# A change to a kernel

A Trainium2 kernel in Tile. Each change is traced through the code before it is run; then its result is given, and at the end why.

## The inputs

From the reference program:

~~~python
D_MODEL = 1024
BATCH = 1
SEQ = 1024
DEPTH = 1
GRID_W = 64
CTX_LEN = 256
N_DIR = 2
S5_WIDTH = 1024
S5_GROUP = 16
S5_GROUPS = S5_WIDTH // S5_GROUP
S5_STATE = 64
S5_DT_MIN = 1e-3
S5_DT_MAX = 1e-1
RWKV_WIDTH = 1024
RWKV_HEAD = 64
RWKV_HEADS = RWKV_WIDTH // RWKV_HEAD
LORA_W = 64
LORA_A = 64
LORA_G = 128
RWKV_COLS = 3 * RWKV_WIDTH + LORA_W + LORA_A + LORA_G
RWKV_SPLITS = (RWKV_WIDTH, 2 * RWKV_WIDTH, 3 * RWKV_WIDTH, 3 * RWKV_WIDTH + LORA_W, 3 * RWKV_WIDTH + LORA_W + LORA_A)
N_IN = S5_WIDTH + RWKV_COLS + 2 * D_MODEL
D_FF = 2816
RMS_EPS = 1e-6
LNX_EPS = 64e-5
kernel_name = "hybrid_s5_rwkv7_convffn_prefix_dit"
_first_inputs = setup_inputs
_narrow_inputs = setup_inputs
~~~

The reference program's inputs, by name, type and shape:

~~~text
x: float32 [1, 1024, 1024]
c: float32 [1, 1024]
ctx: float32 [1, 256, 1024]
c_ctx: float32 [1024]
w_mod: float32 [1, 1024, 6144]
b_mod: float32 [1, 6144]
norm1_g: float32 [1, 1024]
norm2_g: float32 [1, 1024]
w_in: float32 [1, 1024, 6400]
s5_a_re: float32 [1, 2, 64, 64]
s5_a_im: float32 [1, 2, 64, 64]
s5_log_dt: float32 [1, 2, 64]
s5_b_re: float32 [1, 2, 64, 64, 16]
s5_b_im: float32 [1, 2, 64, 64, 16]
s5_c_re: float32 [1, 2, 64, 16, 64]
s5_c_im: float32 [1, 2, 64, 16, 64]
s5_d: float32 [1, 1024]
s5_glu_w: float32 [1, 1024, 2048]
rwkv_mu: float32 [1, 3328]
rwkv_w0: float32 [1, 2, 1024]
rwkv_w_up: float32 [1, 2, 64, 1024]
rwkv_a0: float32 [1, 2, 1024]
rwkv_a_up: float32 [1, 2, 64, 1024]
rwkv_g_up: float32 [1, 128, 1024]
rwkv_k_k: float32 [1, 1024]
rwkv_k_a: float32 [1, 1024]
rwkv_r_k: float32 [1, 2, 16, 64]
rwkv_lnx_g: float32 [1, 1024]
rwkv_lnx_b: float32 [1, 1024]
rwkv_w_out: float32 [1, 1024, 1024]
w_out: float32 [1, 1024, 1024]
ffn_w_up: float32 [1, 1024, 5632]
ffn_conv_w: float32 [1, 3, 5632]
ffn_conv_b: float32 [1, 5632]
ffn_w_down: float32 [1, 2816, 1024]
final_norm_g: float32 [1024]
~~~

## The kernel

This version passes the check below. Parts that the changes do not touch are left out, as marked.

~~~python
import heapq
import math
from contextlib import ExitStack
import numpy as np
import concourse.bass as bass
import concourse.tile as tile
from concourse import mybir
FT = mybir.dt.float32
FR = mybir.dt.float32r
I32 = mybir.dt.int32
AF = mybir.ActivationFunctionType
OP = mybir.AluOpType
# ... lines 13 to 16 left out
CTX = 256
LAT = 1024
T = CTX + LAT
# ... lines 20 to 22 left out
OFF = {}
for _n, _c in (("n1", 8), ("n2", 8), ("fin", 8), ("bmod", 48), ("mu", 26), ("w0", 16), ("a0", 16), ("kk", 8),
               ("ka", 8), ("rk", 16), ("lg", 8), ("lb", 8), ("cw", 132), ("cb", 44), ("c", 8), ("cc", 8)):
    OFF[_n] = _o
    _o += _c
NPAR = _o
class Env:
    pass
def pool(E, st, name, bufs=1, space=None, side=None):
    kw = {"space": space} if space is not None else {}
    if side:
        kw["side"] = side
    if space != MS.DRAM:
        kw["reuse_waits"] = "tile"
    return st.enter_context(E.tc.tile_pool(name=name, bufs=bufs, **kw))
def constants(E):
    nc, p = E.nc, E.const
    E.par_t = p.tile([128, NPAR], FT, name="par_t")
    nc.sync.dma_start(E.par_t, E.I["par"])
    E.par = lambda n, i: E.par_t[:, OFF[n] + i:OFF[n] + i + 1]
    E.ident = p.tile([128, 128], FT, name="ident")
    E.jp = p.tile([128, 128], FT, name="jp")
    nc.gpsimd.iota(E.jp, pattern=[[1, 128]], base=0, channel_multiplier=-1, allow_small_or_imprecise_dtypes=True)
    nc.vector.tensor_scalar(E.ident, E.jp, 0.0, None, op0=OP.is_equal)
    E.ones = p.tile([128, 128], FT, name="ones")
    nc.vector.memset(E.ones, 1.0)
    E.bones = p.tile([128, 128], FT, name="bones")
# ... lines 50 to 52 left out
    E.center = p.tile([128, 128], FT, name="center")
    nc.vector.scalar_tensor_tensor(E.center, E.bones, -1.0 / 64, E.ident, op0=OP.mult, op1=OP.add)
    E.omu = p.tile([128, 26], FT, name="omu")
    nc.vector.tensor_scalar(E.omu, E.par_t[:, OFF["mu"]:OFF["mu"] + 26], -1.0, 1.0, op0=OP.mult, op1=OP.add)
    E.half = p.tile([128, 48], FT, name="half")
    nc.vector.tensor_scalar(E.half[:, 0:32], E.par_t[:, OFF["w0"]:OFF["w0"] + 32], 0.5, None, op0=OP.mult)
    nc.vector.tensor_scalar(E.half[:, 32:48], E.par_t[:, OFF["rk"]:OFF["rk"] + 16], 0.5, None, op0=OP.mult)
    E.ka2 = p.tile([128, 8], FT, name="ka2")
    nc.vector.tensor_scalar(E.ka2, E.par_t[:, OFF["ka"]:OFF["ka"] + 8], -1.0, 2.0, op0=OP.mult, op1=OP.add)
    E.eps = p.tile([128, 5], FT, name="eps")
# ... lines 63 to 66 left out
    E.cond = E.const.tile([128, 8, 2], FT, name="cond")
    nc.scalar.activation(E.cond[:, :, 0], E.par_t[:, OFF["c"]:OFF["c"] + 8], AF.Silu)
    nc.scalar.activation(E.cond[:, :, 1], E.par_t[:, OFF["cc"]:OFF["cc"] + 8], AF.Silu)
    E.mod = E.const.tile([128, 48, 2], FT, name="mod")
def mod_set(E, wp, ps, s, nb=4):
    nc = E.nc
    pm = ps.tile([128, 512], FT, tag=E.dtag, name="pm")
    ms = wp.tile([128, 512], FT, tag="ms", name="ms", bufs=1)
    for q in range(4):
        for kh in (0, 4):
            w = wp.tile([128, 4, 512], FT, tag="wm", name="wm", bufs=nb)
            nc.sync.dma_start(w, E.I["wmod"][4 * s + q, :, kh:kh + 4])
            for k in range(4):
                nc.tensor.matmul(pm[32 * q:32 * q + 2, :], E.cond[:, kh + k, :], w[:, k, :], start=kh + k == 0,
                                 stop=kh + k == 7, tile_position=(0, 32 * q))
        nc.scalar.activation(ms[32 * q:32 * q + 2, :], pm[32 * q:32 * q + 2, :], AF.Copy)
    for q in range(4):
        pt = ps.tile([128, 4, 2], FT, tag=E.dtag, name="pmt")
        for i in range(4):
            nc.tensor.matmul(pt[:, i, :], ms[32 * q:32 * q + 2, 128 * i:128 * i + 128],
                             E.ident[32 * q:32 * q + 2, 32 * q:32 * q + 2], start=True, stop=True,
                             tile_position=(32 * q, 0))
        m0 = 16 * s + 4 * q
        bm = E.par_t[:, OFF["bmod"] + m0:OFF["bmod"] + m0 + 4]
        nc.vector.tensor_add(E.mod[:, m0:m0 + 4, :], pt, bm[:, :, None].to_broadcast([128, 4, 2]))
def inv_rms(E, wp, ps, x, n, out):
    nc = E.nc
    for t0 in range(0, n, 512):
        m = min(512, n - t0)
        pss = ps.tile([128, 512], FT, tag=E.dtag, name="pss")
        for k in range(8):
            sq = wp.tile([128, 512], FT, tag="sq", name="sq")
# ... lines 99 to 101 left out
def rsqrt(E, wp, src, out, scale, eps, lo=None, w=512):
    nc = E.nc
    m = src.shape[-1]
    v = wp.tile([128, w], FT, tag="sq", name="rs_v")[:, :m]
    y = wp.tile([128, w], FT, tag="rs_y", name="rs_y", bufs=1)[:, :m]
    if lo is None:
        nc.vector.tensor_scalar(v, src, scale, eps, op0=OP.mult, op1=OP.add)
    else:
        nc.vector.tensor_scalar(v, src, lo, None, op0=OP.max)
# ... lines 111 to 115 left out
def load_w(E, wp, src, n=1024):
# ... lines 117 to 125 left out
def dense(E, wp, ps, src, rhs, chunks, evac, nk=8):
    nc = E.nc
    hi, lo = load_w(E, wp, src)
    for t0, n in chunks:
# ... lines 130 to 137 left out
def stage_norm(E, hp, spc):
    nc = E.nc
    E.hh = hp.tile([128, 8, T], FR, name="hh")
    E.hl = hp.tile([128, 8, T], FR, name="hl")
    with ExitStack() as st:
        xp = pool(E, st, "xp")
        wp = pool(E, st, "wp0", 2)
        ps = E.ps
# ... lines 146 to 149 left out
        rs = xp.tile([128, T], FT, name="rs")
# ... lines 151 to 157 left out
        for t0, n in CH_ALL:
# ... lines 159 to 161 left out
        for t0, n in CH_ALL:
            c = slice(t0, t0 + n)
            for k in range(8):
                for i, (a, b) in ((1, (0, CTX)), (0, (CTX, T))):
                    a, b = max(a, t0), min(b, t0 + n)
                    if a < b:
                        nc.scalar.activation(x[:, k, a:b], x[:, k, a:b], AF.Identity, scale=g[:, k, i:i + 1],
                                             bias=E.mod[:, k, i:i + 1])
# ... lines 170 to 193 left out
    nc.vector.scalar_tensor_tensor(out, t, 1.0, q.bitcast(FT), op0=OP.add, op1=OP.mult)
def cmul(E, p, ar, ai, br, bi, cr, ci, shape, tag, neg_i=False):
# ... lines 196 to 207 left out
def s5_tables(E, sp, st):
# ... lines 209 to 214 left out
    for d in range(2):
        src = E.I["s5dt"][d:d + 1, :]
# ... lines 217 to 236 left out
    nc.scalar.activation(sh, th, AF.Sin, scale=0.5)
# ... lines 238 to 267 left out
    E.pin = sp.tile([128, 2, 8, G], FT, name="s5_pin")
    E.pout = sp.tile([128, 2, 8, G], FT, name="s5_pout")
# ... lines 270 to 282 left out
    E.s5dd = sp.tile([16, G], FT, name="s5_d")
# ... lines 284 to 296 left out
def s5_pow(E, sp, pw, x, g0, neg_i=False):
    sh = [128, 4, 8, 16]
    pv = [pw[:, r, :, g0:g0 + 4].rearrange("p s g -> p g s")[:, :, :, None].to_broadcast(sh) for r in range(2)]
    xv = [x[:, r][:, :, None, :].to_broadcast(sh) for r in range(2)]
    tr = sp.tile(sh, FT, tag="s5tr", name="s5tr")
# ... lines 302 to 304 left out
def s5_in(E, sp, ps, q):
    nc = E.nc
    S = sp.tile([128, 2, 16, 160], FT, tag="s5S", name="s5S", bufs=2)
    for i4 in range(4):
# ... lines 309 to 312 left out
        tr, ti = s5_pow(E, sp, E.pin, bb, g0)
        bt = sp.tile([128, 4, 2, 128], FT, tag="s5H", name="s5bt", bufs=3)
        for gp in range(2):
            pb = ps.tile([128, 2, 2, 128], FT, tag="ch", name="s5pb")
# ... lines 317 to 330 left out
def s5_scan(E, sp, S, q):
    nc = E.nc
    B = S.rearrange("p r g (k j) -> p r g k j", j=8)
# ... lines 334 to 354 left out
    E.cd = E.dram.tile([16, 128, 3, 512], FT, name="s5cd")
# ... lines 356 to 386 left out
def s5_out(E, sp, ps, S, q):
    nc = E.nc
    for i4 in range(4):
        g0 = 16 * q + 4 * i4
        M = sp.tile([128, 4, 128], FT, tag="s5tt", name="s5M")
# ... lines 392 to 400 left out
        py = ps.tile([128, 4, 128], FT, tag="ch", name="s5py")
# ... lines 402 to 414 left out
        nc.scalar.activation(t, t, AF.Tanh, scale=math.sqrt(2.0 / math.pi))
# ... lines 416 to 420 left out
def shift_lerp(E, m, raw, xs, lat_only):
    nc = E.nc
    def add(pa, pb, out, src):
        nc.vector.scalar_tensor_tensor(out, src, E.par_t[pa:pb, OFF["mu"] + m:OFF["mu"] + m + 1], out,
                                       op0=OP.mult, op1=OP.add)
    cuts = [0, 832, 1664, 2496, 3328]
    for qi in range(4):
        pa, pb = max(cuts[qi] - 128 * m, 0), min(cuts[qi + 1] - 128 * m, 128)
# ... lines 429 to 447 left out
def stage_a(E):
    nc = E.nc
    with ExitStack() as st:
# ... lines 451 to 454 left out
        ps = E.ps
# ... lines 456 to 459 left out
        E.u_load = u_load
# ... lines 461 to 476 left out
        def k_job(j):
# ... lines 478 to 480 left out
            rs = wp.tile([128, 320], FT, tag="kkr", name="kkr", bufs=1)
            for t0, n in [(i, 320) for i in range(0, T, 320)]:
                sq = wp.tile([128, 320], FT, tag="sq", name="sqk")
# ... lines 484 to 492 left out
        S = s5_in(E, sp, ps, 0)
        for q in range(4):
# ... lines 495 to 500 left out
            S = nxt
# ... lines 502 to 507 left out
        for j in range(8):
# ... lines 509 to 512 left out
            for i in range(0, 10, 4):
                pv = ps.tile([128, 4, 128], FT, tag="pz", name="pvt")
# ... lines 515 to 519 left out
            for c in (slice(0, CTX), slice(CTX, T)):
                src, dst = (E.vT_d[j, d, c].rearrange("t (h c) -> h t c", h=2) for d in range(2))
# ... lines 522 to 526 left out
    E.mask = p.tile([128, 64], FT, name="mask")
    for h in range(2):
        o = slice(64 * h, 64 * h + 64)
        nc.vector.tensor_scalar(E.mask[o], E.jp[o, o], 0.0, None, op0=OP.is_ge)
    E.m65 = p.tile([128, 4 * 65], FT, name="m65")
# ... lines 532 to 535 left out
OWN = (slice(0, 64), slice(64, 128))
# ... lines 537 to 546 left out
        self.eng, self.cost, self.emit = eng, cost, emit
        self.deps = [x for x in deps if x is not None]
        self.succ, self.due, self.take, self.give, self.ready = [], 1e9, None, None, 0.0
        self.cols, self.fill, self.tag, self.key = 0.0, None, None, False
LAG = {"p": 0.27, "a": 0.22, "v": 0.22, "g": 0.25, "s": 2.2, None: 0.0}
LX, LS = 0.0, 0.0
class Plan:
# ... lines 554 to 556 left out
    def add(self, eng, cost, deps, emit=None, take=None, give=None):
        n = Node(eng, cost * (PEF if eng == "p" else 1.0), deps, emit)
        n.take, n.give = take, give
        self.nodes.append(n)
        return n
    def order(self):
# ... lines 563 to 572 left out
        first = [n.due for n in nodes]
# ... lines 574 to 589 left out
        wait = {e: [] for e in LAG}
# ... lines 591 to 602 left out
        def arrive(n):
            heapq.heappush(wait[n.eng], (n.ready, seq[id(n)], n))
# ... lines 605 to 619 left out
        while True:
# ... lines 621 to 625 left out
            done = True
            while hot and hot[0][0] < now - 3.4:
                total -= hot.pop(0)[1]
            for e in heaps:
                w, h = wait[e], heaps[e]
# ... lines 631 to 635 left out
                if w:
                    nxt = min(nxt, w[0][0])
                    done = False
                if h or (e == "p" and fills):
                    done = False
# ... lines 641 to 695 left out
        self.plan, self.tile, self.users = plan, tile, []
    def renew(self):
        n = self.plan.add(None, 0.0, self.users)
        self.users = []
        return n
def prep_nodes(E, g, c0, d, k):
    nc, j, pl = E.nc, g.j, E.plan
# ... lines 703 to 707 left out
    t0 = 64 * c0
    if d == 1 and lat:
        t0 = CTX + T - t0 - n
    ts = slice(t0, t0 + n)
    bs = slice(t0 - CTX, t0 - CTX + n)
    o_ = (lambda t: t) if d == 0 else (lambda t: t[:, ::-1])
    blk = g.B[c0]
    lane = E.lanes[k % LANES]
    own = lane.renew()
    gates = [own, blk.gate, g.Lgate[bi], g.PCgate, g.wlload, E.wload]
    kk, kx, r, ta, P, PI, BK = (lane.tile[x] for x in ("kk", "kx", "r", "ta", "P", "PI", "BK"))
    Q, BT, L = blk.Q[:, d], blk.BT[:, d], batch(g.L[bi], bi)[:, d, i0:i0 + 4]
    RB = blk.RB[:, d] if lat else None
    use = []
    def op(eng, cost, deps, emit, **kw):
        x = pl.add(eng, cost, deps, emit, **kw)
        use.append(x)
        x.tag = (g.idx, c0, d)
        return x
    def dma(dst, src):
        return op("s", 0.5, [own], lambda: nc.sync.dma_start(dst, src))
    lkk, lkx = dma(kk, E.kk_d[j, :, ts]), dma(kx, E.k_d[j, :, ts])
    lr = dma(r, E.r_d[j, :, bs]) if lat else None
    ms = op("g", 0.1, [own], lambda: nc.gpsimd.memset(P[:, :, 0:1], 0.0))
    zn = op("p", 0.88, gates, None, take="F")
    zn.cols = 2048
# ... lines 734 to 736 left out
    zn.emit = z
    th = []
    for half in range(2):
        b = 16 * half + 8 * d + j
        def tanh(half=half, b=b):
            src = o_(E.ps(zn)[:, n * half:n * half + n])
            nc.scalar.activation(ta if half else P[:, :, 1:65], src if half else v3(src), AF.Tanh,
                                 bias=E.half[:, b:b + 1], scale=0.5)
        th.append(op("a", 0.36, [zn, ms], tanh, give=zn))
# ... lines 746 to 749 left out
    epi = op("a", 0.4, [scan], lambda: nc.scalar.activation(PI, P[:, :, 1:65], AF.Exp, scale=KAP,
                                                             bias=E.eps[:, 2:3]))
    ep = op("a", 0.31, [epi], lambda: nc.scalar.activation(P, P, AF.Exp, scale=-KAP))
    pc = op("g", 0.1, [ep], lambda: nc.gpsimd.tensor_copy(g.PC.tile[:, d, c0:c0 + nb], P[:, :, 64]))
    q = [op("v", 0.34, [ep, lkk], lambda o=OWN[e], e=e: nc.vector.scalar_tensor_tensor(
        Q[o, e, :, 0:64], v3(o_(kk))[o], -1.0, P[o, :, 0:64], op0=OP.mult, op1=OP.mult)) for e in range(2)]
    t1 = op("v", 0.34, [th[1]] + q, lambda: nc.vector.scalar_tensor_tensor(kk, o_(ta), 1.0, kk, op0=OP.add,
                                                                           op1=OP.mult))
    tid = op("g", 0.54, [t1], lambda: nc.gpsimd.tensor_scalar(ta, ta, E.par("ka", j), E.ka2[:, j:j + 1], op0=OP.mult,
                                                              op1=OP.add))
    tk = op("v", 0.34, [tid, lkx], lambda: nc.vector.tensor_mul(ta, ta, o_(kx)))
    bk = [op("v", 0.34, [t1, epi], lambda o=OWN[e], e=e: nc.vector.tensor_mul(
        BK[o, :, 128 * e:128 * e + 64], v3(o_(kk))[o], PI[o])) for e in range(2)]
    bkk = op("v", 0.34, [tk, epi], lambda: nc.vector.tensor_mul(BK[:, :, 64:128], v3(ta), PI))
    rq = []
    if lat:
        rq = [op("v", 0.34, [ep, lr], lambda o=OWN[e], e=e: nc.vector.tensor_mul(
            Q[o, e, :, 64:128], v3(o_(r))[o], P[o, :, 1:65])) for e in range(2)]
# ... lines 768 to 774 stand in the diff
        nc.gpsimd.affine_select(x, x, pattern=[[0, 4]] + [[1, 2]] * lat + [[1, 64]], compare_op=OP.is_gt, fill=0.0, base=0,
                                channel_multiplier=-1)
    mq, mrb = [], []
    for e in range(2):
        o, x = OWN[e], OWN[1 - e]
        sc = []
        for h in range(2):
            deps = [bk[e], bkk, q[e]] + (rq[e:e + 1] if lat else []) + sc
            w = op("p", (0.42 if lat else 0.22), deps, None, take=None if h else "F")
            sc.append(w)
            def mm(h=h, e=e, o=o, first=sc[0]):
                pt = E.ps(first).rearrange("p (q t) -> p q t", t=128)
                for i in (2 * h, 2 * h + 1):
                    nc.tensor.matmul(pt[:, i, 0:nn], BK[o, i, 64 * e:64 * e + 128], Q[o, e, i, 0:nn], start=True,
                                     stop=True)
            w.emit, w.cols = mm, 4 * nn
        pt = lambda f=sc[0]: E.ps(f).rearrange("p (q t) -> p q t", t=128)
        lev = op("a", 0.27, [sc[1]], lambda o=o, pt=pt: nc.scalar.activation(L[o], pt()[o, :, 0:64], AF.Copy),
                 give=sc[0])
        g.Lnodes[bi].append(lev)
        lev.key = True
        g.L[bi].users.append(lev)
        dst = Q[x, e, :, 0:nn]
        cp = op("a", 0.48 if lat else 0.27, [sc[1]], lambda x=x, dst=dst, pt=pt: nc.scalar.activation(
            dst, pt()[x, :, 0:nn], AF.Copy), give=sc[0])
        mq.append(op("g", 0.64 if lat else 0.38, [cp], lambda dst=dst: mask(dst)))
        if lat:
            mrb.append(op("v", 0.34, [sc[1]], lambda o=o, pt=pt: nc.vector.tensor_mul(
                RB[o], pt()[o, :, 64:128], E.mask[o, None, :].to_broadcast([64, 4, 64])), give=sc[0]))
    bt = []
    for e in range(2):
        pb = op("p", 0.22, [bk[e], bkk, blk.gate], None, take="F")
        def tr(pb=pb, e=e, o=OWN[e]):
            pt = E.ps(pb)[:, 0:256].rearrange("p (i t) -> p i t", t=64)
            for i in range(nb):
                nc.tensor.transpose(pt[:, i], BK[o, i, 64 * e:64 * e + 128], E.ident[o, o])
        pb.emit = tr
        bt.append(op("a", 0.27, [pb], lambda pb=pb, e=e: nc.scalar.activation(
            BT[:, :, e, :], E.ps(pb)[:, 0:256].rearrange("p (i t) -> p i t", t=64), AF.Copy), give=pb))
    lane.users += use
    g.wlusers += use[:12]
    g.PC.users.append(pc)
    blk.users += q + rq + mq + mrb + bt
    blk.x[d] = q + rq + mq
    blk.y[d], blk.bt[d], blk.pc[d] = mrb, bt, pc
def inverse_nodes(E, g, bi):
    nc, pl = E.nc, E.plan
    nb = BATCHES[bi][1]
    m = 2 * nb
    L, S, M = g.L[bi], E.inv, E.mrg
# ... lines 825 to 833 left out
    sq = lambda t, o, m0, m1, c0, c1: t[o].rearrange("l (m w) -> l m w", w=16)[:, m0:m1, c0:c1]
    gate, mgate, txg = S.renew(), M.renew(), g.TXgate[bi]
    use = []
    def op(eng, cost, deps, emit, **kw):
        x = pl.add(eng, cost, deps, emit, **kw)
        use.append(x)
        x.cols = 40
        return x
    st = [op("s", 0.5, g.Lnodes[bi], lambda h=h, s=s, ln=ln: nc.sync.dma_start(
        LD[ln].rearrange("c s t -> s c t"), Lf[s:s + 32, 0:m, 32 * h:32 * h + 32])) for h, s, ln in grp]
    last = [op("s", 0.5, st + [gate], lambda o=o, b=b: nc.sync.dma_start(
        sq(LN, o, 0, 16, 0, 16), LD[0:4 * m, b, b])) for o, b in half]
    al = slice(0, 64 + 4 * m)
    for s in range(14, -1, -1):
        lo, hi = s + 1, 16
        k = hi - lo
        last = [op("v", 0.07 + k * k / 960.0, last, lambda lo=lo, hi=hi, k=k, s=s: nc.vector.tensor_tensor(
            out=PR[al, :k * k].rearrange("l (c m) -> l c m", c=k), in0=sq(TN, al, lo, hi, lo, hi).rearrange("l m c -> l c m"),
            in1=LN[al, None, 16 * s + lo:16 * s + hi].to_broadcast([64 + 4 * m, k, k]), op=OP.mult))]
        last = [op("v", 0.07 + k * k / 960.0, last, lambda lo=lo, hi=hi, k=k, s=s: nc.vector.tensor_reduce(
# ... lines 854 to 859 left out
    use = []
    at = [op("s", 0.5, sa + [mgate], lambda s=s, ln=ln: nc.sync.dma_start(AT[s:s + 32, 0:m], AD[ln].rearrange("c s t -> s c t")))
          for h, s, ln in grp]
    tb = [op("s", 0.5, sn + [mgate], lambda s=s, ln=ln: nc.sync.dma_start(
        TB[s:s + 16, 0:m], TD[ln, 16:32, :].rearrange("c s t -> s c t"))) for h, s, ln in grp]
    tx = [op("s", 0.5, sn + [txg], lambda h=h, s=s, ln=ln: nc.sync.dma_start(
        Tf[s:s + 32, 0:m, 32 * h:32 * h + 32], TD[ln].rearrange("c s t -> s c t"))) for h, s, ln in grp]
    def merge(deps, cost, width, mm, cut=8, n=m, c00=0):
# ... lines 868 to 877 left out
    def mm1(pz, i, c):
        for h, s, ln in grp:
            r = slice(s, s + 16)
            nc.tensor.matmul(pz[r, i, :], Lf[r, c, 32 * h + 16:32 * h + 32], AT[r, c, 0:16], start=True, stop=True,
                             tile_position=(s, s))
# ... lines 883 to 886 left out
    def mm3(pz, i, c):
        for h, s, ln in grp[0:2]:
            r = slice(s, s + 16)
            nc.tensor.matmul(pz[s:s + 32, i, :], TB[r, c, :], ZT[r, c, 0:16], start=True, stop=True,
                             tile_position=(s, s))
    cost16 = 0.06 + m / 75.0
    f, w, pz = merge(at, 0.08, 16, mm1)
    z1 = [op("a", cost16, [w], lambda s=s, pz=pz: nc.scalar.activation(ZT[s:s + 16, 0:m, 0:16], pz()[s:s + 16], AF.Copy),
             give=f) for h, s, ln in grp]
# ... lines 896 to 901 left out
    g.tx[bi] = [None, None]
# ... lines 903 to 916 left out
        g.tx[bi][d] = [op("a", 0.32, [w], lambda s=s, pz=pz, cs=cs: nc.scalar.activation(
            Tf[s:s + 32, cs, 32:64], pz()[s:s + 32], AF.Copy), give=f) for s in (0, 64)]
# ... lines 919 to 921 left out
def chain_nodes(E, g):
    nc, pl, j = E.nc, E.plan, g.j
    ED = [(e, d) for d in range(2) for e in range(2)]
    at = lambda i: (g.B[i // 4 * 4], i % 4)
    due = lambda i: (20 * g.idx + i + 1) * PERIOD / 20
    def values(c0):
        B, t0 = g.B[c0], 64 * c0
        sl, gate = E.SV.next()
        B.SV, B.SVgate, B.SVslot = sl.tile, gate, sl
        for d in range(2):
            for e in range(2):
                src = E.vT_d[j, d, t0:t0 + 256, 64 * e:64 * e + 64].rearrange("(i t) c -> t i c", t=64)
# ... lines 934 to 937 left out
    zero = pl.add("v", 0.3, [g.B[0].SVgate], lambda SV=g.B[0].SV: [nc.vector.memset(SV[OWN[e], :, e, 0, :], 0.0)
# ... lines 939 to 941 left out
    def step(i):
        lat, end = i >= 4, i == NCH - 1
        bi = BATCH(i)
        B, s = at(i)
        TX, si = g.TX[bi], i - BATCHES[bi][0]
        Q, SV, BT = B.Q, B.SV, B.BT
        RB = B.RB if lat else None
        use = []
        def op(eng, cost, deps, emit, **kw):
            x = pl.add(eng, cost, deps, emit, **kw)
            use.append(x)
            return x
        ex, sp, nx, eu = [], [], [None, None], []
        for d in range(2):
            sl = E.X[d][(20 * g.idx + i) % 2]
            X = sl.tile
# ... lines 958 to 966 left out
        y1 = None
        if lat:
            y1 = op("p", 0.26, state[0] + state[1] + B.x[0] + B.x[1], None, take="Y")
            def m1(n=y1):
# ... lines 971 to 975 left out
            y1.emit, y1.cols = m1, 512
        if not end:
            for d in range(2):
                sl = E.SP[d][(20 * g.idx + i) % 2]
                w = sl.renew()
                sp.append([op("a", 0.24, state[d] + [B.pc[d], w], lambda d=d, e=e, sl=sl: nc.scalar.activation(
                    sl.tile[OWN[e]], SV[OWN[e], d, e, s, :], AF.Copy, scale=g.PC.tile[OWN[e], d, i:i + 1]))
                    for e in range(2)])
                sl.users += sp[d]
        for d in range(2):
            X = E.X[d][(20 * g.idx + i) % 2]
            u = op("p", 0.14, [ex[d]] + g.tx[bi][d], None)
# ... lines 988 to 991 left out
            u.emit, u.cols = mu, 128
            X.users.append(u)
            TX.users.append(u)
            r = []
            for e in range(2):
                if d == 0:
                    r.append(op("v", 0.135, [u, nx[d], y1] + (sp[d] if sp else []), lambda d=d, e=e, u=u: nc.vector.tensor_copy(
                        SV[OWN[e], d, e, s, :], E.ps(u)[OWN[e], 0:64])))
                else:
                    r.append(op("a", 0.105, [u, nx[d], y1] + (sp[d] if sp else []), lambda d=d, e=e, u=u: nc.scalar.activation(
                        SV[OWN[e], d, e, s, :], E.ps(u)[OWN[e], 0:64], AF.Copy)))
            eu.append(r + (sp[d] if sp else []))
            E.tail[d] = r
        if not end:
# ... lines 1006 to 1008 left out
            for d in range(2):
                u = op("p", 0.14, eu[d] + B.bt[d], None)
                u.bank = 4 + d
                def ms(n=u, d=d):
# ... lines 1013 to 1015 left out
                u.emit, u.cols = ms, 256
                sl = E.SP[d][(20 * g.idx + i) % 2]
                state[d] = [op("v", 0.2, [u, BN.SVgate] + sp[d], lambda d=d, e=e, u=u, SP=sl.tile:
# ... lines 1019 to 1023 left out
                sl.users += state[d]
                BN.SVslot.users += state[d]
                g.PC.users += state[d] + sp[d]
        if lat:
            y2 = op("p", 0.26, eu[0] + eu[1] + B.y[0] + B.y[1], None)
            def m2(n=y1):
                pY = E.ps(n)[:, 0:128].rearrange("p (d t) -> p d t", d=2)
                for e, d in ED:
                    nc.tensor.matmul(pY[OWN[e], d], SV[OWN[e], d, e, s, :], RB[OWN[e], d, s, :], start=False,
                                     stop=d == 1, skip_group_check=True)
            y2.emit, y2.cols = m2, 256
            ey = op("a", 0.16, [y2], lambda n=y1: nc.scalar.activation(
                RB[:, :, s, :], E.ps(n)[:, 0:128].rearrange("p (d t) -> p d t", d=2), AF.Copy), give=y1)
            ey.due = due(i) + 2
# ... lines 1038 to 1088 stand in the diff
        self.slots, self.i = [Slot(plan, t) for t in tiles], 0
    def next(self):
        self.i += 1
        s = self.slots[(self.i - 1) % len(self.slots)]
        return s, s.renew()
def filler_nodes(E, p):
    nc, pl = E.nc, E.plan
    tiles = lambda n, k, sh, dt: [p.tile(sh, dt, tag=f"{n}{i}", name=f"{n}{i}") for i in range(k)]
    xh, xl = (p.tile([128, 8, 512], FR, tag=n, name=n) for n in ("fxh", "fxl"))
    raws = Ring(pl, tiles("fr", NRAW, [128, 512], FT))
    ws = Ring(pl, list(zip(tiles("fwh", NW, [128, 512], FR), tiles("fwl", NW, [128, 512], FR))))
    outs = Ring(pl, tiles("fo", NOUT, [128, 512], FT))
    state = [None, None, None, None]
    xs = Slot(pl, None)
    def add(eng, cost, deps, emit, **kw):
        n = pl.add(eng, cost, deps, emit, **kw)
        n.fill = FDUE
        return n
    def split(src, hi, lo, deps, scale=1.0):
        raw, gate = raws.next()
        ld = add("s", 0.5, [gate], lambda: nc.sync.dma_start(raw.tile, src))
        h = add("a", 0.48, [ld] + deps, lambda: nc.scalar.activation(hi, raw.tile, AF.Copy, scale=scale))
        l = add("v", 0.55, [h], lambda: nc.vector.scalar_tensor_tensor(lo, raw.tile, scale, hi, op0=OP.mult, op1=OP.subtract))
        raw.users = [h, l]
        return [h, l]
    def dense(src, have, evac):
        first = None
        for half in range(2):
            w, gate = ws.next()
            hi, lo = w.tile
            parts = split(src[:, 512 * half:512 * half + 512], hi, lo, [gate])
            for q in range(0, 4, FGRP):
                k = 4 * half + q
                n = add("p", 0.64 * FGRP, sum((have[k + i] for i in range(FGRP)), parts), None, take=None if first else "D")
                first = first or n
                def mm(k=k, hi=hi, lo=lo, first=first, q=q):
                    o = E.ps(first)
                    for i in range(FGRP):
                        c = slice(128 * (q + i), 128 * (q + i) + 128)
                        nc.tensor.matmul(o, hi[:, c], xh[:, k + i], start=k + i == 0, stop=False)
                        nc.tensor.matmul(o, hi[:, c], xl[:, k + i], start=False, stop=False)
                        nc.tensor.matmul(o, lo[:, c], xh[:, k + i], start=False, stop=k + i == 7)
                n.emit, n.cols = mm, 1536 * FGRP
                w.users.append(n)
                xs.users.append(n)
                if state[2]:
                    n.deps.append(state[2])
                state[2] = n
        evac(first, n)
    def gate(i, t0):
        def evac(first, last):
            o, g = outs.next()
            src = lambda: E.ps(first)
            if i < 8:
                dst, mem = o.tile.rearrange("p (s n) -> p n s", s=8), o.tile.rearrange("p (s n) -> p s n", s=8)
                src = lambda: E.ps(first).rearrange("p (n s) -> p n s", s=8)
                out = E.sg_d[i].rearrange("p (s n) -> p s n", s=8)[:, :, t0 // 8:t0 // 8 + 64]
            else:
                dst = mem = o.tile
                out = E.sg_d[i, :, t0:t0 + 512]
            n = add("a", 0.48, [last, g], lambda: nc.scalar.activation(dst, src(), AF.Tanh, scale=0.5), give=first)
            o.users = [add("g", 1.0, [n], lambda: nc.gpsimd.dma_start(out, mem))]
        return evac
    def glu(i, t0):
        m, c = i // 2, slice(t0, t0 + 512)
        def evac_b(first, last):
            sb, g = outs.next()
            n = add("a", 0.48, [last, g], lambda: nc.scalar.activation(sb.tile, E.ps(first), AF.Tanh), give=first)
            state[3] = sb, n
        def evac_a(first, last):
            sb, n = state[3]
            sg, g = outs.next()
            ld = add("s", 0.5, [g, written[m]], lambda: nc.sync.dma_start(sg.tile, E.sg_d[m, :, c]))
            x = add("v", 0.65, [last, n], lambda: nc.vector.scalar_tensor_tensor(
                sb.tile, sb.tile, 1.0, E.ps(first), op0=OP.add, op1=OP.mult), give=first)
            y = add("v", 0.6, [x, ld], lambda: nc.vector.scalar_tensor_tensor(
                sb.tile, sg.tile, 1.0, sb.tile, op0=OP.add, op1=OP.mult))
            o = add("g", 1.0, [y], lambda: nc.gpsimd.dma_start(E.acc_d[m, :, c], sb.tile))
            sg.users, sb.users = [ld, y], [n, x, y, o]
        return evac_a if i % 2 else evac_b
    written = {}
    for phase in range(4):
        t0 = 512 * (phase % 2)
        g = xs.renew()
        src = E.ge_d if phase >= 2 else E.xn_d
        have = [split(src[q, :, t0:t0 + 512], xh[:, q], xl[:, q], [g], 0.25 if phase >= 2 else 1.0) for q in range(8)]
        for i in range(16):
            if phase < 2:
                dense(E.I["win"][34 + i], have, gate(i, t0))
                written[i] = pl.nodes[-1]
            else:
                dense(E.I["glu"][i // 2 + 8 * (1 - i % 2)], have, glu(i, t0))
def stage_b(E, js=range(8)):
    nc = E.nc
    with ExitStack() as st:
        E.plan = pl = Plan({"F": (0, 1, 2, 3), "Y": (6,), "D": (7,)})
        tile_ = lambda p, sh, n: p.tile(sh, FT, tag=n, name=n)
        E.pc = pool(E, st, "pc")
        rwkv_consts(E)
        p = pool(E, st, "pinv")
        E.inv = Slot(pl, {n: tile_(p, [128, 256], n) for n in ("LN", "TN", "TT")})
        E.inv.tile["PR"] = tile_(p, [128, 225], "PR")
        E.mrg = Slot(pl, {n: tile_(p, [128, 16, 32], n) for n in ("AT", "ZT", "TB")})
        nc.gpsimd.memset(E.inv.tile["TN"], 0.0)
        nc.gpsimd.memset(E.inv.tile["TN"][:, 0:256:17], 1.0)
        E.tail = [[], []]
        E.nbatch = 0
        TXs = Ring(pl, [tile_(p, [128, 16, 64], f"TX{k}") for k in range(2)])
        for x in TXs.slots:
            nc.gpsimd.memset(x.tile, 0.0)
        Ls = Ring(pl, [tile_(p, [128, 16, 64], f"L{k}") for k in range(2)])
        E.X = [[Slot(pl, tile_(p, [128, 64], f"X{d}{k}")) for k in range(2)] for d in range(2)]
        E.SP = [[Slot(pl, tile_(p, [128, 64], f"SP{d}{k}")) for k in range(2)] for d in range(2)]
        PCs = [Slot(pl, tile_(p, [128, 2, NCH], f"PC{k}")) for k in range(3)]
        wls = Ring(pl, [tile_(p, [128, 2, 2, 128], f"wl{k}") for k in range(2)])
        for x in wls.slots:
            nc.gpsimd.memset(x.tile, 0.0)
        E.lanes = []
        for k in range(LANES):
            q = pool(E, st, f"lane{k}")
            t = {n: tile_(q, [128, 256], f"{n}{k}") for n in ("kk", "kx", "r", "ta")}
            t.update(P=tile_(q, [128, 4, 65], f"P{k}"), PI=tile_(q, [128, 4, 64], f"PI{k}"),
                     BK=tile_(q, [128, 4, 192], f"BK{k}"))
            E.lanes.append(Slot(pl, t))
        E.SV = Ring(pl, [tile_(p, [128, 2, 2, 4, 64], f"SV{k}") for k in range(2)])
        ring = []
        for k in range(NBLK):
            q = pool(E, st, f"blk{k}")
            b = Group()
            b.Q = tile_(q, [128, 2, 2, 4, 128], f"Q{k}")
            b.BT = tile_(q, [128, 2, 4, 2, 64], f"BT{k}")
            b.RB = tile_(q, [128, 2, 4, 64], f"RB{k}")
            b.users = []
            ring.append(b)
        nl = k = 0
# ... lines 1224 to 1232 stand in the diff
                for half, n in enumerate(("w_up", "a_up")):
                    nc.sync.dma_start(wl.tile[64 * half:64 * half + 64, :, half], E.I[n].rearrange("d l c -> l d c")[
                        :, :, j * 128:(j + 1) * 128])
            g.wlload = pl.add("s", 1.0, [gate], load)
            g.wlusers = wl.users
            g.PC = PCs[idx % 3]
            g.PCgate = g.PC.renew()
            g.TX, g.TXgate, g.L, g.Lgate, g.Lnodes = [], [], [], [], []
            return g
        def blk_of(g, c0):
            nonlocal nl
            t = ring[nl % NBLK]
            nl += 1
            b = Group()
            b.Q, b.BT, b.RB = t.Q, t.BT, t.RB
            b.gate = pl.add(None, 0.0, t.users)
            b.users = t.users = []
            b.x, b.y, b.bt, b.pc, b.out = [None] * 2, [None] * 2, [None] * 2, [None] * 2, []
            g.B[c0] = b
        for idx, j in enumerate(js):
            g = pair(idx, j)
            for bi, (i0, n) in enumerate(BATCHES):
                L, gate = Ls.next()
                g.L.append(L)
                g.Lgate.append(gate)
                g.Lnodes.append([])
                for c0 in range(i0 + n - 4, i0 - 1, -4) if bi == 0 else range(i0, i0 + n, 4):
                    blk_of(g, c0)
                    for d in range(2):
                        prep_nodes(E, g, c0, d, k)
                        k += 1
                for x, y in zip((g.TX, g.TXgate), TXs.next()):
                    x.append(y)
                inverse_nodes(E, g, bi)
                if bi == 0:
                    step, done = chain_nodes(E, g), 0
# ... lines 1269 to 1274 stand in the diff
        ET = mybir.EngineType
        with E.tc.manual_schedule(engines={ET.PE, ET.Activation, ET.DVE}):
            for n in todo:
                if n.emit is not None:
                    n.emit()
def split_in(E, hi, lo, x):
    E.nc.scalar.activation(hi, x, AF.Copy)
    E.nc.vector.tensor_sub(lo, x, hi)
def stage_c(E):
    nc = E.nc
    CHS = ((0, 512), (512, 512))
    st = ExitStack()
    wp = pool(E, st, "wpC", 2)
    ps = E.ps
    s_r, s_m = ExitStack(), ExitStack()
    def operand(name, side="right", st=s_r):
        gp = pool(E, st, name, side=side)
        hi = gp.tile([128, 8, LAT], FR, name=name + "h")
# ... lines 1293 to 1304 stand in the diff
        nc.sync.dma_start(t, E.yg_d[i])
        split_in(E, yh[:, i, :], yl[:, i, :], t)
    gt = E.const.tile([128, 8], FT, name="gt")
    nc.vector.tensor_scalar(gt, E.mod[:, 16:24, 0], 0.5, None, op0=OP.mult)
    for m in range(8):
        sg = wp.tile([128, LAT], FT, tag="ld", name="sgb")
        nc.sync.dma_start(sg, E.sg_d[8 + m])
        av = gp.tile([128, 8, 128], FT, tag="av", name="av", bufs=2)
        nc.sync.dma_start(av.rearrange("p s n -> p (s n)"), E.acc_d[m])
        def evac(pt, t0, n):
            tmp = gp.tile([128, 512], FT, tag="tmp", name="mt", bufs=2)
            nc.vector.scalar_tensor_tensor(tmp, sg[:, t0:t0 + n], 1.0, pt, op0=OP.add, op1=OP.mult)
# ... lines 1317 to 1319 left out
        dense(E, wp, ps, E.I["rwo"][m], rhs, CHS, evac)
    s_r.close()
    s_hx = ExitStack()
    hx = pool(E, s_hx, "hxp", side="right").tile([128, 8, LAT], FT, name="hx")
    for m in range(8):
        xt = wp.tile([128, LAT], FT, tag="ld", name="xt")
        nc.sync.dma_start(xt, E.I["xT"][128 * m:128 * m + 128, :])
# ... lines 1327 to 1329 left out
        dense(E, wp, ps, E.I["wo"][m], rhs_m, CHS, evac)
# ... lines 1331 to 1335 left out
    nc.vector.scalar_tensor_tensor(g2, E.mod[:, 32:40, 0], 1.0, E.par_t[:, OFF["n2"]:OFF["n2"] + 8],
                                   op0=OP.add, op1=OP.mult)
    rs = gp.tile([128, LAT], FT, name="rs2")
    with ExitStack() as s_n:
        inv_rms(E, pool(E, s_n, "nrm", side="left"), ps, lambda k, t0, m: hx[:, k, t0:t0 + m], LAT, rs)
    for k in range(8):
        t = wp.tile([128, LAT], FT, tag="ld", name="h2t")
        nc.vector.tensor_mul(t, hx[:, k, :], rs)
        nc.vector.tensor_scalar(t, t, g2[:, k:k + 1], E.mod[:, 24 + k, 0:1], op0=OP.mult, op1=OP.add)
        split_in(E, h2[:, k, :], h2l[:, k, :], t)
    s_hx.close()
    s_p = ExitStack()
    p = pool(E, s_p, "ffp", side="right").tile([128, 22, LAT], FT, name="p")
    def conv(m, out):
# ... lines 1350 to 1352 left out
        def evac(pt, t0, n):
            nc.scalar.activation(z[:, 1 + t0:1 + t0 + n], pt, AF.Copy)
            nc.scalar.activation(out[:, t0:t0 + n], pt, AF.Identity, scale=E.par("cw", 44 + m), bias=E.par("cb", m))
        dense(E, wp, ps, E.I["up"][m], rhs, CHS, evac)
        nc.vector.scalar_tensor_tensor(out, z[:, 0:LAT], E.par("cw", m), out, op0=OP.mult, op1=OP.add)
        nc.vector.scalar_tensor_tensor(out, z[:, 2:LAT + 2], E.par("cw", 88 + m), out, op0=OP.mult, op1=OP.add)
    for m in range(22):
        zg = wp.tile([128, LAT], FT, tag="ld", name="zg")
# ... lines 1361 to 1371 left out
    with ExitStack() as st2:
        pd = pool(E, st2, "psd", 1, MS.PSUM)
        for t0, n in CHS:
            o = [pd.tile([128, 512], FT, tag=f"o{m}", name=f"o{m}") for m in range(8)]
            for k in range(22):
                ph = dp.tile([128, 512], FR, tag="ph", name="ph")
                pl = dp.tile([128, 512], FR, tag="pl", name="pl")
# ... lines 1379 to 1389 left out
    rs = dp.tile([128, LAT], FT, tag="rs3", name="rs3", bufs=1)
    inv_rms(E, dp, E.ps, lambda k, t0, m: hx[:, k, t0:t0 + m], LAT, rs)
    for m in range(8):
        o = wp.tile([128, LAT], FT, tag="ld", name="o")
        nc.vector.scalar_tensor_tensor(o, hx[:, m, :], E.par("fin", m), rs, op0=OP.mult, op1=OP.mult)
# ... lines 1395 to 1404 left out
    def tile(self, shape, dt, tag=None, name=None):
        return self.p.tile(shape, dt, tag=tag, name=name, bufs=self.nb[tag])
def body(tc, I, O, stages="abc", dumps=()):
    E = Env()
    E.tc, E.nc, E.I, E.O = tc, tc.nc, I, O
# ... lines 1410 to 1416 left out
    E.dump = dump
    def ps_alloc(nb=None):
        E.ps = PsumPool(E, nb or {"d": 4})
    def ps_free():
        E.ps.st.close()
    E.ps_alloc, E.ps_free = ps_alloc, ps_free
    E.nraw = 1
    with ExitStack() as st:
        E.const = pool(E, st, "const")
        E.dram = pool(E, st, "dram", 1, MS.DRAM)
        dt = lambda n, s: E.dram.tile(s, FT, name=n, tag=n)
        E.u_d = dt("u_d", [8, 128, 8, 160])
        E.ge_d = dt("ge_d", [8, 128, LAT])
        E.r_d = dt("r_d", [8, 128, LAT])
        E.k_d = dt("k_d", [8, 128, T])
        E.kk_d = dt("kk_d", [8, 128, T])
        E.v_d = dt("v_d", [8, 128, T])
        E.sg_d = dt("sg_d", [16, 128, LAT])
        E.yg_d = dt("yg_d", [8, 128, LAT])
        E.y_d = dt("y_d", [8, 2, 128, LAT])
        E.gd_d = dt("gd_d", [128, LAT])
        E.bon_d = dt("bon_d", [8, 2, 128, LAT])
        E.wda_d = dt("wda_d", [128, T])
        E.xn_d = dt("xn_d", [8, 128, LAT])
        E.vT_d = dt("vT_d", [8, 2, T, 128])
        E.inv_d = [[dt(f"{n}{k}", [64, 32, 32]) for n in ("LD", "TD", "AD")] for k in range(3)]
        E.acc_d = dt("acc_d", [8, 128, LAT])
        E.hx_d = dt("hx_d", [8, 128, LAT])
        constants(E)
        with ExitStack() as st0:
            zero = pool(E, st0, "zero").tile([64, 256], FT, name="zero")
# ... lines 1448 to 1477 left out
    tiles = lambda w: np.ascontiguousarray(
        w.reshape(8, 128, w.shape[1] // 128, 128).transpose(2, 1, 0, 3).reshape(w.shape[1] // 128, 128, 1024))
# ... lines 1480 to 1518 left out
~~~

## The check

Each version is built for the chip and then run in the instruction-level simulator with its race detector on. The run must end, and the outputs must be finite and agree with the reference within bounds. A version can fail by a data race, a semaphore race, a deadlock, NaN or inf, wrong values, a read of memory that it has not written, or a refusal by the build. The simulator fills memory that was never written with NaN and refuses most reads of bytes that still belong to an earlier tile. Tile gives a tile its slot at its first write; tiles of one tag take their slots in the order in which the code first writes them, while other ready work may be reordered; a deadlock over slots is found when the kernel is built.

## Change 1, to the kernel above

~~~diff
--- before.py
+++ after.py
@@ -768,7 +768,7 @@
         rkh = E.half[:, 32 + 8 * d + j:33 + 8 * d + j]
         bon = op("v", 0.4, [tk] + rq, lambda: nc.vector.scalar_tensor_tensor(r, o_(ta), rkh, r, op0=OP.mult,
                                                                               op1=OP.mult))
-        op("g", 1.0, [bon], lambda: nc.gpsimd.dma_start(E.bon_d[j, d, :, bs], r))
+        g.done.append(op("g", 1.0, [bon], lambda: nc.gpsimd.dma_start(E.bon_d[j, d, :, bs], r)))
     def mask(x):
         if lat:
             x = x.rearrange("p c (f t) -> p c f t", t=64)
@@ -1038,51 +1038,101 @@
             B.out.append(ey)
             if s == 3:
                 for d in range(2):
-                    op("g", 1.0, B.out, lambda d=d: nc.gpsimd.dma_start(
-                        E.y_d[j, d, :, 64 * (i - 7):64 * (i - 3)], RB[:, d].rearrange("p c t -> p (c t)")))
+                    g.done.append(op("g", 1.0, B.out, lambda d=d: nc.gpsimd.dma_start(
+                        E.y_d[j, d, :, 64 * (i - 7):64 * (i - 3)], RB[:, d].rearrange("p c t -> p (c t)"))))
         B.users += use
         B.SVslot.users += use
     return step
-def group_final(E, fp, j, ptag="d"):
-    nc, ps = E.nc, E.ps
-    gw = fp.tile([128, 128], FT, tag="gw", name="gw")
-    nc.sync.dma_start(gw, E.I["g_up"][:, j * 128:(j + 1) * 128])
+def final_nodes(E, g):
+    nc, pl, j = E.nc, E.plan, g.j
+    done = pl.add(None, 2.0, g.done)
     for t0 in (0, 512):
+        sl, gate = E.fin.next()
+        Y, y1, b0, b1, vb, gd = (sl.tile[:, i] for i in range(6))
+        gw = E.gw[id(sl)]
         c = slice(t0, t0 + 512)
-        tl = {}
-        for n, src in (("y0", E.y_d[j, 0, :, c]), ("y1", E.y_d[j, 1, :, 512 - t0:1024 - t0]),
-                       ("b0", E.bon_d[j, 0, :, c]), ("b1", E.bon_d[j, 1, :, c]), ("v", E.v_d[j, :, CTX + t0:CTX + t0 + 512]), ("gd", E.gd_d[:, c])):
-            tl[n] = fp.tile([128, 512], FT, tag=n, name="f" + n)
-            nc.sync.dma_start(tl[n], src)
-        Y, sq, vb = tl["y0"], tl["y1"], tl["v"]
-        nc.vector.tensor_add(Y, Y, tl["y1"][:, ::-1])
-        pm = ps.tile([128, 512], FT, tag=ptag, name="pcen")
-        nc.tensor.matmul(pm, E.center, Y, start=True, stop=True)
-        nc.scalar.activation(Y, pm, AF.Copy)
-        nc.scalar.activation(sq, Y, AF.Square)
-        pv = ps.tile([128, 512], FT, tag=ptag, name="pvar")
-        nc.tensor.matmul(pv, E.bones, sq, start=True, stop=True)
-        rs = fp.tile([128, 512], FT, tag="rs", name="frs")
-        nc.scalar.activation(rs, pv, AF.Abs_reciprocal_sqrt, scale=1.0 / 64, bias=E.eps[:, 3:4])
-        nc.scalar.activation(sq, rs, AF.Square)
-        nc.vector.scalar_tensor_tensor(sq, pv, 64 * 64e-5, sq, op0=OP.add, op1=OP.mult)
-        nc.scalar.activation(sq, sq, AF.Identity, scale=-0.5 / 64, bias=E.eps[:, 4:5])
-        nc.vector.tensor_mul(Y, Y, rs)
-        nc.vector.tensor_mul(Y, Y, sq)
-        nc.vector.tensor_add(tl["b0"], tl["b0"], tl["b1"])
-        pb = ps.tile([128, 512], FT, tag=ptag, name="pbon")
-        nc.tensor.matmul(pb, E.bones, tl["b0"], start=True, stop=True)
-        nc.vector.tensor_mul(vb, vb, pb)
-        nc.vector.scalar_tensor_tensor(Y, Y, E.par("lg", j), vb, op0=OP.mult, op1=OP.add)
-        pg = ps.tile([128, 512], FT, tag=ptag, name="pgate")
-        nc.tensor.matmul(pg, gw, tl["gd"], start=True, stop=True)
-        nc.vector.scalar_tensor_tensor(Y, Y, E.par("lb", j), pg, op0=OP.add, op1=OP.mult)
-        nc.gpsimd.dma_start(E.yg_d[j, :, c], Y)
+        use = []
+        def op(eng, cost, deps, emit, **kw):
+            n = pl.add(eng, cost, deps, emit, **kw)
+            n.fill = FDUE
+            use.append(n)
+            return n
+        def load(dst, src):
+            return op("s", 0.5, [gate, done], lambda: nc.sync.dma_start(dst, src))
+        def mm(w, x, deps):
+            n = op("p", 0.88, deps, None, take="F")
+            n.emit, n.cols = lambda: nc.tensor.matmul(E.ps(n), w, x, start=True, stop=True), 2048
+            return n
+        ly = [load(Y, E.y_d[j, 0, :, c]), load(y1, E.y_d[j, 1, :, 512 - t0:1024 - t0])]
+        lb = [load(b0, E.bon_d[j, 0, :, c]), load(b1, E.bon_d[j, 1, :, c])]
+        lv, lg = load(vb, E.v_d[j, :, CTX + t0:CTX + t0 + 512]), load(gd, E.gd_d[:, c])
+        lw = load(gw, E.I["g_up"][:, j * 128:(j + 1) * 128])
+        a = op("v", 0.6, ly, lambda Y=Y, y1=y1: nc.vector.tensor_add(Y, Y, y1[:, ::-1]))
+        pc = mm(E.center, Y, [a])
+        a = op("a", 0.48, [pc], lambda Y=Y, pc=pc: nc.scalar.activation(Y, E.ps(pc), AF.Copy), give=pc)
+        a = op("a", 0.48, [a], lambda Y=Y, y1=y1: nc.scalar.activation(y1, Y, AF.Square))
+        pv = mm(E.bones, y1, [a])
+        b = op("v", 0.6, lb, lambda b0=b0, b1=b1: nc.vector.tensor_add(b0, b0, b1))
+        pb = mm(E.bones, b0, [b])
+        vb_ = op("v", 0.6, [pb, lv], lambda vb=vb, pb=pb: nc.vector.tensor_mul(vb, vb, E.ps(pb)), give=pb)
+        rs = b1
+        def inv(pv=pv, rs=rs, y1=y1):
+            nc.scalar.activation(rs, E.ps(pv), AF.Abs_reciprocal_sqrt, scale=1.0 / 64, bias=E.eps[:, 3:4])
+            nc.scalar.activation(y1, rs, AF.Square)
+        a = op("a", 3.5, [pv, b], inv, give=pv)
+        m = op("v", 0.6, [a], lambda pv=pv, y1=y1: nc.vector.scalar_tensor_tensor(
+            y1, E.ps(pv), 64 * 64e-5, y1, op0=OP.add, op1=OP.mult), give=pv)
+        n_ = op("a", 0.48, [m], lambda y1=y1: nc.scalar.activation(y1, y1, AF.Identity, scale=-0.5 / 64, bias=E.eps[:, 4:5]))
+        m = op("v", 0.6, [a], lambda Y=Y, rs=rs: nc.vector.tensor_mul(Y, Y, rs))
+        m = op("v", 0.6, [m, n_], lambda Y=Y, y1=y1: nc.vector.tensor_mul(Y, Y, y1))
+        m = op("v", 0.6, [m, vb_], lambda Y=Y, vb=vb: nc.vector.scalar_tensor_tensor(
+            Y, Y, E.par("lg", j), vb, op0=OP.mult, op1=OP.add))
+        pg = mm(gw, gd, [lg, lw])
+        m = op("v", 0.6, [m, pg], lambda Y=Y, pg=pg: nc.vector.scalar_tensor_tensor(
+            Y, Y, E.par("lb", j), E.ps(pg), op0=OP.add, op1=OP.mult), give=pg)
+        op("g", 1.0, [m], lambda Y=Y, c=c: nc.gpsimd.dma_start(E.yg_d[j, :, c], Y))
+        sl.users += use
+def mod_nodes(E, s):
+    nc, pl = E.nc, E.plan
+    first = last = None
+    q4 = range(4)
+    for k in range(8):
+        sl, gate = E.fin.next()
+        ld = pl.add("s", 0.5, [gate], lambda sl=sl, k=k: nc.sync.dma_start(
+            sl.tile[:, 0:4], E.I["wmod"][4 * s:4 * s + 4, :, k, :].rearrange("q p c -> p q c")))
+        wait = pl.add(None, 2.0, [ld])
+        n = pl.add("p", 0.95, [wait, last], None, take=None if first else "F")
+        first = first or n
+        def mm(k=k, sl=sl):
+            for q in q4:
+                nc.tensor.matmul(E.ps(first)[32 * q:32 * q + 2], E.cond[:, k, :], sl.tile[:, q], start=k == 0, stop=k == 7,
+                                 tile_position=(0, 32 * q))
+        n.emit, n.cols, n.fill = mm, 128, FDUE
+        sl.users = [ld, n]
+        last = n
+    sl, gate = E.fin.next()
+    ms = sl.tile[:, 0]
+    cp = [pl.add("a", 0.48, [last, gate], lambda q=q: nc.scalar.activation(
+        ms[32 * q:32 * q + 2], E.ps(first)[32 * q:32 * q + 2], AF.Copy), give=first) for q in q4]
+    n = pl.add("p", 1.2, cp, None, take="F")
+    def tr():
+        for q in q4:
+            for i in range(4):
+                nc.tensor.matmul(E.ps(n)[:, 8 * q + 2 * i:8 * q + 2 * i + 2], ms[32 * q:32 * q + 2, 128 * i:128 * i + 128],
+                                 E.ident[32 * q:32 * q + 2, 32 * q:32 * q + 2], start=True, stop=True,
+                                 tile_position=(32 * q, 0))
+    n.emit, n.fill = tr, FDUE
+    m0 = 16 * s
+    bm = E.par_t[:, OFF["bmod"] + m0:OFF["bmod"] + m0 + 16]
+    a = pl.add("v", 0.15, [n], lambda: nc.vector.tensor_add(
+        E.mod[:, m0:m0 + 16, :], E.ps(n)[:, 0:32].rearrange("p (m t) -> p m t", t=2), bm[:, :, None].to_broadcast([128, 16, 2])),
+        give=n)
+    sl.users = cp + [n]
 LANES, PERIOD, SLACK, EVAC, STRETCH = 2, 120.0, 3.0, 5.0, 3.0
 FORCE, WARM = 4200.0, 5000.0
 TICK, HOT, COLD = 3.413, 3060.0, 1.75
 PEF = 1.0
-NBLK, NRAW, NW, NOUT = 6, 2, 2, 4
+NBLK, NRAW, NW, NOUT, NFIN = 5, 2, 2, 4, 1
 FDUE, FGRP = 8.0, 1
 class Ring:
     def __init__(self, plan, tiles):
@@ -1224,9 +1274,13 @@
         E.wda = tile_(p, [128, T], "wda")
         E.wload = pl.add("s", 0.5, [], lambda: nc.sync.dma_start(E.wda, E.wda_d))
         E.ps = lambda n: E.banks[n.bank]
+        E.fin = Ring(pl, [tile_(p, [128, 6, 512], f"fin{k}") for k in range(NFIN)])
+        E.gw = {id(x): tile_(p, [128, 128], f"gw{k}") for k, x in enumerate(E.fin.slots)}
+        for s in (1, 2):
+            mod_nodes(E, s)
         def pair(idx, j):
             g = Group()
-            g.idx, g.j, g.B, g.tx = idx, j, {}, [None] * 3
+            g.idx, g.j, g.B, g.tx, g.done = idx, j, {}, [None] * 3, []
             wl, gate = wls.next()
             g.wl = wl.tile
             def load():
@@ -1269,6 +1323,7 @@
                 for done in range(done, i0 + n - (bi < 2)):
                     step(done)
                 done += 1
+            final_nodes(E, g)
         filler_nodes(E, p)
         todo = pl.order()
         E.span = pl.span
@@ -1293,12 +1348,6 @@
         lo = gp.tile([128, 8, LAT], FR, name=name + "l")
         return gp, hi, lo, lambda k, t0, n: (hi[:, k, t0:t0 + n], lo[:, k, t0:t0 + n])
     gp, yh, yl, rhs = operand("yg")
-    with ExitStack() as s_f:
-        fp = pool(E, s_f, "fp", 2)
-        for m in range(8):
-            group_final(E, fp, m)
-            if m in (0, 4):
-                mod_set(E, fp, ps, 1 + m // 4, 2)
     _, mh, ml, rhs_m = operand("mx", "left", s_m)
     for i in range(8):
         t = wp.tile([128, LAT], FT, tag="ld", name="ygt")
~~~

### Trace

1. The hunks, in order.
- `prep_nodes`: the `bon_d` store node is appended to the new list `g.done`.
- `step`: both `y_d` store nodes are appended to `g.done`.
- `group_final` becomes `final_nodes`: plan nodes on slot `E.fin` (six 512-column planes) and `gw`, matmuls with `take="F"`, writing `yg_d`.
- New `mod_nodes`: `wmod` loads into `E.fin`, two "F" banks, writes `E.mod[:, 16s:16s+16]`.
- Constants: `NBLK` 6 to 5, `NFIN = 1`.
- `stage_b`: tiles `fin0` [128, 6, 512] and `gw0` [128, 128]; `mod_nodes` for s = 1, 2; `g.done = []`.
- `final_nodes(E, g)` is called after each pair.
- `stage_c`: pool `fp`, the `group_final` calls and `mod_set` for s = 1, 2 are removed.

2. SBUF. Added per partition: `fin0` 6·512·4 = 12288 B and `gw0` 512 B, 12800 B in all. One block is removed: Q 2·2·4·128·4 = 8192, BT 2·4·2·64·4 = 4096, RB 2·4·64·4 = 2048, 14336 B in all. Stage b shrinks by 1536 B.

3. Does `NBLK = 5` close a cycle in the plan? Blocks cover 4 of 20 chunks, so a pair takes 5 blocks. The next pair's block on slot n waits by `b.gate = pl.add(None, 0.0, t.users)` on nodes of this pair, which were added earlier. A node can only name nodes that exist already, so the graph stays acyclic.

4. Late binding in `final_nodes`. `load(dst, src)` and `mm(w, x, deps)` bind their arguments per call, and `n` is local to `mm`. The other lambdas carry `Y=Y`, `pc=pc`, `c=c` as defaults; `j` is fixed per call. In `mod_nodes`, `mm` reads `first`, set at k = 0 and unchanged after. `tr` and the add read `n`, whose last value is the transposing node they mean. No name resolves to a wrong trip.

5. Arithmetic of `final_nodes` against the old code. `rs = b1` replaces the own `rs` tile. `inv` writes `b1` and depends on `[pv, b]`, where `b` is `tensor_add(b0, b0, b1)`, the last reader of the old `b1`. `inv` overwrites `y1` after `pv`, the matmul that reads the squares. `Y*rs` follows `inv`, which follows `pv`, the Square and `pc`. The sequence of products matches the old lines. For t0 = 0 `y1` is columns 512:1024 reversed, for t0 = 512 columns 0:512, as before.

6. Who writes the DRAM that the loads read? `y_d` is stored at i = 7, 11, 15, 19, columns 0:256 up to 768:1024, and all these stores are in `g.done`. The `bon_d` stores of the latent blocks are in it too. `done` is built after the last `step`, and each load has `[gate, done]`, so it is emitted after the stores. `v_d` and `gd_d` are written in no printed line of stage b; their writers are left out.

7. Slot reuse with `NFIN = 1`. Each `E.fin.next()` renews on the previous users: `[ld, n]` per k, then `cp + [n]`, then `use`, which holds the `yg_d` store and `pg`, the reader of `gw`. The chain runs mod 1, mod 2, then 16 halves in turn. At k = 0 `mod_nodes` takes an "F" bank and holds it through eight loads, which wait only on its own matmuls. `pv` holds a bank until `inv` and the following vector node, and `inv` needs `b` but not `pb`, so no node here waits for a second bank while its first cannot be given. `Plan.order` is left out.

8. First half of `mod_nodes`. The source `wmod[4s:4s+4, :, k, :]` rearranged is [128, 4, 512], equal to `sl.tile[:, 0:4]`. For each k the four matmuls write partitions 0:2, 32:34, 64:66, 96:98 of one bank, and at k = 0 all four have `start`. The groups are now interleaved. The Trainium skill, "PSUM — Partial Sum Buffer", states that a first matmul clears the bits only over the quadrants it writes, and that groups in different quadrants of a bank are independent. Each q has its own quadrant, so the sums survive. All four use row position 0 and differ in column tile, which may share a bank.

9. The copies `cp` write `ms[32q:32q+2]`, and `tr` reads only those rows. Stale `wmod` data in the other partitions of plane 0 is never read.

10. Second half, `tr`. One node has one bank, `E.ps(n)`. By hand:
- q = 0: operands on partitions 0:2, `tile_position=(0, 0)`, output columns 0:2, 2:4, 4:6, 6:8, all 128 partitions.
- q = 1: partitions 32:34, `(32, 0)`, columns 8:16.
- q = 3: partitions 96:98, `(96, 0)`, columns 24:32.

Every matmul has `start=True, stop=True`, so cleared bits do no harm, and column 8q + 2i is m = 4q + i, as the add expects. Are the writes of different q kept apart? These are four row tiles writing the same bank on the same four quadrants, issued back to back on TensorE. The Trainium skill, "PSUM — Partial Sum Buffer", says different row tiles must not access one bank at the same time, that software has to synchronise them, and that such writes collide, with silently wrong sums at one or two columns per matmul. The Trainium skill, "TensorE: Matmul & The Clock Gate", says matmuls start and end in program order but that those on different row groups run concurrently, so order alone does not separate them.

11. What kept them apart before? The removed path had `pt = ps.tile([128, 4, 2], FT, tag=E.dtag, name="pmt")` inside `for q in range(4)`, one PSUM tile and hence one bank per row tile. In `tr` that separation is gone. The outputs of q = 0 and q = 1 are disjoint columns, so no data dependency links them. The node waits for all four `cp` first, so the 16 matmuls are ready together and no other instruction or wait lies between i = 3 of one q and i = 0 of the next. The inverse stage's `mm1` and `mm3` use `tile_position=(s, s)`, where the output quadrant changes with the row tile; `tr` keeps column position 0 for all four. No printed line orders these writes.

12. Remaining places. The final add reads one PSUM input and one SBUF input on VectorE, which is legal. It is not among the slot's users, but it does not touch `ms`. `E.mod[:, 16:48]` is first read in stage c (`gt`, `g2`), after stage b has emitted both adds. The removed block took only pool `fp` with it; `ps` is still used by `dense`. The `yg_d` reads in stage c follow the stores of stage b.

13. Weighing. Space shrinks, closures bind correctly, and slot and DRAM orders close on printed dependencies. A stall in the unseen planner over "F" banks is possible but not shown. The bank conflict in `tr` holds on every schedule, for s = 1 first and again for s = 2, and the plan emits it before any `final_nodes` work because of the slot chain. The forecast is a PSUM bank conflict between row tiles, reported as a data race.

Verdict before the run: it fails with a data race (chance of passing: 22 in 100).

### Result

The version failed with a data race.

~~~text
PsumBankConflict: PSUM bank conflict (core 0): PE WRITE(bank3_7638) and the earlier PE WRITE(bank3_7638) both use PSUM bank 6, partitions 0-31, and nothing orders them: the earlier instruction is PE instruction #3326 and engine PE is only synchronized with PE instructions through #3316. PSUM collision: two Tensor Engine matmuls from different row tiles (stationary operands at SBUF partitions 0 and 32, tiling mode 32x128) write the same PSUM bank quadrant (partitions 0-127 and 0-127) without ordering. The PE array runs different row tiles of one tiling mode concurrently; on trn2 this is NRT error 1004 (PSUM_COLLISION) at 4 or more fp32 columns per matmul and silently wrong sums at 1-2 columns.
Prior Instruction I-8291 :  PE Matmult out=[dt.float32@bank3_7638_set+6:[[512, 128], [1, 2]]] in=[dt.float32@ident_87_set:[[128, 2], [1, 2]], dt.float32@fin0_7738_set+384:[[3072, 2], [1, 128]]] start_tensor_calc=True stop_tensor_calc=True tile_size=(32, 128) tile_position=(0, 0) 
Current Instruction I-8292 :  PE Matmult wait:S[Activation_49]>=874 out=[dt.float32@bank3_7638_set+8:[[512, 128], [1, 2]]] in=[dt.float32@ident_87_set+4128:[[128, 2], [1, 2]], dt.float32@fin0_7738_set+98304:[[3072, 2], [1, 128]]] start_tensor_calc=True stop_tensor_calc=True tile_size=(32, 128) tile_position=(32, 0) 
~~~

## Trying a fix

Steps 10 and 11 found it: I-8291 is q = 0, i = 3, position (0, 0); I-8292 is q = 1, i = 0, position (32, 0), both in bank 6. Its Activation wait covers the copy, not the earlier PE write. One full-height row tile removes the pairing without extra banks.

~~~diff
--- before.py
+++ after.py
@@ -1119,7 +1119,6 @@
         for q in q4:
             for i in range(4):
-                nc.tensor.matmul(E.ps(n)[:, 8 * q + 2 * i:8 * q + 2 * i + 2], ms[32 * q:32 * q + 2, 128 * i:128 * i + 128],
-                                 E.ident[32 * q:32 * q + 2, 32 * q:32 * q + 2], start=True, stop=True,
-                                 tile_position=(32 * q, 0))
+                nc.tensor.matmul(E.ps(n)[:, 8 * q + 2 * i:8 * q + 2 * i + 2], ms[:, 128 * i:128 * i + 128],
+                                 E.ident[:, 32 * q:32 * q + 2], start=True, stop=True)
     n.emit, n.fill = tr, FDUE
     m0 = 16 * s
~~~

All 16 matmuls now contract over 128 partitions, so queue order suffices. Columns 32q and 32q + 1 of `ident` pick the two copied rows. The other rows of plane 0 hold `wmod` data from the k = 7 load into the only slot: written, and multiplied by zero, harmless if finite. Outputs, banks and space stay unchanged. The remaining risk is a fault in the later `final_nodes` or the left-out `Plan.order`, which this stop hid. Chance of passing: 77 in 100.

The patched version passed the check.

The run confirms that one full-height row tile clears the conflict and that no later stage fails the check; the patched version was not run on a chip. It cures the fault. The matmuls of q = 0 now read the rows of all four copies, so they have to wait for all four. It also rests on finite `wmod` values in the uncopied rows of plane 0, which `tr` now reads. No other printed place shows the same slip.

## Why change 1 failed

The rule that decides the case is the one that step 10 gives: different row tiles of one tiling mode must not write one bank quadrant at the same time, and software has to order them. In `mod_set`, `pt = ps.tile([128, 4, 2], ...)` inside the `q` loop protected the same matmuls. A chip would be harmed: at two columns per matmul, the message gives silently wrong sums.

The trace in hindsight. Step 10 decided it, with step 11 naming the lost per-`q` tile.

One phrase in step 11 is false: "no other instruction or wait lies between i = 3 of one q and i = 0 of the next". The message shows an Activation wait on the later matmul, likely for the copy of its `ms` rows; it orders nothing against the earlier PE write. The clause before it, "so the 16 matmuls are ready together", is too strong as well: the plan's `cp` dependencies order the emission, while the matmul of q = 1 still has a wait of its own.

Steps 6 and 7 rested on left-out lines (the writers of `v_d` and `gd_d`, `Plan.order`). The build completed, and the patched version keeps `take="F"` on both nodes and passes, so the planner stall of step 13 did not occur. Step 7's "no node here waits for a second bank while its first cannot be given" was still too strong: `pg` depends only on `[lg, lw]`, and its bank is given by the last product, which needs `pc`, `pv` and `pb` to have taken theirs. Its "eight loads" should be seven, since the load of k = 0 comes before the node that takes the bank.

To carry over. When a loop of matmuls with different row `tile_position` values is folded from one PSUM tile per trip into one bank, check whether two row tiles of one tiling mode now write the same bank quadrant. Disjoint columns and program order on TensorE do not separate them, nor does a wait on another engine's instruction that no wait orders after the earlier matmul.
